# A change to a kernel

A Trainium2 kernel in Tile. Each change is traced through the code before it is run; then its result is given, and at the end why.

## The inputs

From the reference program:

~~~python
D_MODEL = 1024
BATCH = 1
SEQ = 1024
DEPTH = 1
ML_WIDTH = D_MODEL
ML_HEADS = 4
ML_HEAD_DIM = ML_WIDTH // ML_HEADS
ML_CHUNK = 128
CONV_WIDTH = 5
DA_WIDTH = D_MODEL
DA_HEADS = 8
DA_V_DIM = DA_WIDTH // DA_HEADS
DA_QK_DIM = DA_V_DIM // 2
Q_BLOCK = 128
ROPE_THETA = 10000.0
NORM_EPS = 1e-6
SEG_SIZES = (ML_WIDTH,) * 5 + (4 * ML_HEADS,) + (DA_WIDTH,) * 4 + (D_MODEL,) * 2
PROJ_WIDTH = sum(SEG_SIZES)
kernel_name = "hybrid_mlstm_diffattn_gated_block"
_drawn_inputs = setup_inputs
def setup_inputs(seed: int = 0) -> dict:
    key = jax.random.key(seed)
    ks = jax.random.split(key, 14)
    f32 = jnp.float32
    x = jax.random.normal(ks[0], (BATCH, SEQ, D_MODEL), f32)
    positions = (jnp.arange(SEQ, dtype=jnp.int32)[None, :]
                 + jax.random.randint(ks[1], (BATCH, 1), 0, 1024, dtype=jnp.int32))
    norm_g = 1.0 + 0.02 * jax.random.normal(ks[2], (DEPTH, D_MODEL), f32)
    w_in = jax.random.normal(ks[3], (DEPTH, D_MODEL, PROJ_WIDTH), f32) * D_MODEL ** -0.5
    zeros_h = jnp.zeros((ML_HEADS,), f32)
    f_off = jnp.linspace(3.0, 6.0, ML_HEADS, dtype=f32)
    gate_offsets = jnp.stack([zeros_h, f_off, zeros_h, f_off])
    ml_gate_b = 0.1 * jax.random.normal(ks[4], (DEPTH, 4, ML_HEADS), f32) + gate_offsets[None]
    ml_conv_w = jax.random.normal(ks[5], (DEPTH, CONV_WIDTH, 2 * ML_WIDTH), f32) * CONV_WIDTH ** -0.5
    ml_norm_g = 1.0 + 0.02 * jax.random.normal(ks[6], (DEPTH, ML_HEADS, ML_HEAD_DIM), f32)
    da_lambda = 0.1 * jax.random.normal(ks[7], (DEPTH, 4, DA_QK_DIM), f32)
    da_subln_g = 1.0 + 0.02 * jax.random.normal(ks[8], (DEPTH, DA_V_DIM), f32)
    gate_b = 0.02 * jax.random.normal(ks[9], (DEPTH, 2, D_MODEL), f32)
    w_branch_a = jax.random.normal(ks[10], (DEPTH, ML_WIDTH, D_MODEL), f32) * ML_WIDTH ** -0.5
    w_branch_b = jax.random.normal(ks[11], (DEPTH, DA_WIDTH, D_MODEL), f32) * DA_WIDTH ** -0.5
    w_out = jax.random.normal(ks[12], (DEPTH, D_MODEL, D_MODEL), f32) * D_MODEL ** -0.5
    final_g = 1.0 + 0.02 * jax.random.normal(ks[13], (D_MODEL,), f32)
    return {"x": x, "positions": positions, "norm_g": norm_g, "w_in": w_in,
            "ml_gate_b": ml_gate_b, "ml_conv_w": ml_conv_w, "ml_norm_g": ml_norm_g,
            "da_lambda": da_lambda, "da_subln_g": da_subln_g, "gate_b": gate_b,
            "w_branch_a": w_branch_a, "w_branch_b": w_branch_b, "w_out": w_out,
            "final_g": final_g}
def setup_inputs(seed=0):
    import zlib
    import numpy as np
    out = dict(_drawn_inputs(seed))
    spreads = {}
    factors = {'norm_g': 4.497, 'ml_norm_g': 8.0, 'da_subln_g': 8.0, 'gate_b': 8.0, 'final_g': 2.741}
    for name, (base, spread) in spreads.items():
        noise = np.random.default_rng([zlib.crc32(name.encode()), seed]).standard_normal(out[name].shape)
        drawn = base * np.exp(spread * noise) if base else spread * noise
        out[name] = __import__('jax').numpy.asarray(drawn.astype(out[name].dtype))
    for name, factor in factors.items():
        out[name] = (out[name] * factor).astype(out[name].dtype)
    return out
~~~

## The kernel

This version passes the check below. Parts that the changes do not touch are left out, as marked.

~~~python
import numpy as np
import concourse.bass as bass
import concourse.tile as tile
from concourse import mybir
from concourse.masks import make_identity
F32 = mybir.dt.float32
F32R = mybir.dt.float32r
I32 = mybir.dt.int32
AF = mybir.ActivationFunctionType
ALU = mybir.AluOpType
AX = mybir.AxisListType
S = 1024
D = 1024
EPS = 1e-6
NH_A, DH = 4, 256
NH_B = 8
L = 256
NC = S // L
NB = L // 128
LAMBDA_INIT = 0.8 - 0.6 * float(np.exp(-0.0))
OFF = dict(aq=0, ak=1024, av=2048, ao=3072, az=4096, ag=5120, bq=5136, bk=6160, bv=7184, bz=8208, ga=9232, gb=10256)
PI = float(np.pi)
def two_pi_parts():
    full = 2.0 * np.pi
    p1 = np.floor(full * 2.0 ** 9) / 2.0 ** 9
    p2 = np.floor((full - p1) * 2.0 ** 21) / 2.0 ** 21
    p3 = float(np.float32(full - p1 - p2))
    return float(p1), float(p2), p3
INF = 1.0e9
FILL = (2, 0, 0, 0, 0, 0, 0, 3, 3, 1, 1, 0, 1, 0)
MM = 0.214
TP = 0.109
LAG = dict(Th=2.5, Sh=1.7, PVh=4.9, Mh=8.3, Fh=4.5, qk=5.3, T=6.8, PV=3.9, M=0.3, F=1.4, TTh=2.0, TT=1.8, POh=1.0,
           PO=1.5, Wh=2.4, W=22.0, STh=2.1, ST=4.9, th=1.7, t=4.5, aq=1.4, outh=8.1, out=30.4, G=3.9)
class Unit:
    __slots__ = ("cost", "fn", "keys", "tag", "hold", "name", "after", "lane")
    def __init__(self, cost, fn, keys=(), tag=None, hold=0.0, name=None, after=(), lane=0):
        self.cost, self.fn, self.keys = cost, fn, keys
        self.tag, self.hold, self.name, self.after, self.lane = tag, hold, name, after, lane
def wide(t):
    return t.rearrange("p k e -> p (k e)").rearrange("p (k e) -> p k e", e=256)
class Weaver:
    def __init__(self):
        self.now, self.free, self.ends, self.banks, self.out, self.coming = 0.0, {}, {}, {}, [], set()
    def ready(self, u):
        t = 0.0
        for n, d in u.after:
            t = max(t, self.ends.get(n, INF if n in self.coming else 0.0) + d)
        if u.tag:
            held = sorted(self.free.get(u.tag, []))
            n = self.banks.get(u.tag, 1)
            if len(held) >= n:
                t = max(t, held[-n])
        return t
    def put(self, u):
        self.now = max(self.now, self.ready(u)) + u.cost
        if u.tag:
            self.free[u.tag] = (self.free.get(u.tag, []) + [self.now + u.hold])[-8:]
        if u.name:
            self.ends[u.name] = self.now
        self.out.append(u)
    def add(self, *units):
        for u in units:
            self.put(u)
    def weave(self, *lists):
        lanes = {}
        for i, un in enumerate(lists):
            total, c = sum(u.cost for u in un) or 1.0, 0.0
            for u in un:
                lanes.setdefault((i, u.lane), []).append((c / total, u))
                c += u.cost
        self.coming = {u.name for un in lists for u in un if u.name}
        heads = list(lanes.values())
        while heads:
            best = min(heads, key=lambda l: (max(self.ready(l[0][1]), self.now), l[0][0]))
            u = best.pop(0)[1]
            self.put(u)
            self.coming.discard(u.name)
            heads = [l for l in heads if l]
class Block:
    def __init__(self, tc, A):
        self.tc, self.nc, self.A = tc, tc.nc, A
        nc = self.nc
        self.v, self.a, self.p, self.t, self.q = nc.vector, nc.scalar, nc.gpsimd, nc.tensor, nc.sync
        self.wt = {}
        self.raws = {}
        for n in ("w1", "w2", "wy", "wr"):
            setattr(self, n, _Late(self, "_" + n))
        self.gc = {}
    def mm(self, out, pairs):
        n = len(pairs)
        for i, (l, r) in enumerate(pairs):
            self.t.matmul(out, lhsT=l, rhs=r, start=(i == 0), stop=(i == n - 1))
    def tr(self, out, in_):
        k = in_.shape[0]
        self.t.transpose(out, in_, self.ident[0:k, 0:k])
    def rsqrt(self, pool, ssq, scale, bias, name, bufs=1):
        shp = list(ssq.shape)
        t = lambda n: pool.tile(shp, F32, name=f"{name}_{n}", tag=f"rsq{n}{shp[1]}", bufs=bufs)
        val, y, w = t("v"), t("y"), t("w")
        if isinstance(bias, float):
            self.v.tensor_scalar(out=val, in0=ssq, scalar1=scale, scalar2=bias, op0=ALU.mult, op1=ALU.add)
        else:
            self.v.scalar_tensor_tensor(out=val, in0=ssq, scalar=scale, in1=bias, op0=ALU.mult, op1=ALU.add)
        self.p.tensor_tensor(out=y, in0=val, in1=self.mhalf[:, 0:shp[1]], op=ALU.pow)
        self.v.tensor_tensor(out=w, in0=y, in1=y, op=ALU.mult)
        self.v.tensor_tensor(out=w, in0=w, in1=val, op=ALU.mult)
        self.v.tensor_scalar(out=w, in0=w, scalar1=-0.5, scalar2=1.5, op0=ALU.mult, op1=ALU.add)
        self.v.tensor_tensor(out=y, in0=y, in1=w, op=ALU.mult)
        return y
    def col_src(self, key):
        kind = key[0]
        if kind == "w_in":
            return self.A["w_in"][0][:, key[1]:key[1] + 128]
        return self.A[kind][0][:, key[1]:key[1] + 128]
    def load_raw(self, key):
        if key in self.raws:
            return self.raws[key]
        raw = self.wpool.tile([128, 8, 128], F32, name="raw", tag="raw")
        if key[0] == "ag":
            src = self.A["w_in"][0][:, OFF["ag"]:OFF["ag"] + 16]
            self.q.dma_start(out=raw[:, :, 0:16], in_=src.rearrange("(k p) e -> p k e", p=128))
        elif key[0] in ("av", "bv"):
            o = OFF[key[0]] + 256 * key[1]
            src = self.A["w_in"][0][512 * key[2]:512 * key[2] + 512, o:o + 256]
            self.q.dma_start(out=wide(raw), in_=src.rearrange("(k p) e -> p k e", p=128))
        else:
            self.q.dma_start(out=raw, in_=self.col_src(key).rearrange("(k p) e -> p k e", p=128))
        self.raws[key] = raw
        return raw
    def load_w(self, key):
        if key in self.wt:
            return
        wH = self.wpool.tile([128, 8, 128], F32R, name="wH", tag="wH")
        wL = self.wpool.tile([128, 8, 128], F32R, name="wL", tag="wL")
        wHf = wH.bitcast(F32)
        if key[0] == "rope":
            _, h, half = key
            for i, seg in enumerate(("bq", "bk")):
                raw = self.load_raw(("w_in", OFF[seg] + h * 128))
                src = raw.rearrange("p k (j t i) -> p k j t i", j=2, t=2)[:, :, :, half, :]
                c = slice(64 * i, 64 * i + 64)
                vw = lambda x: x[:, :, c].rearrange("p k (j i) -> p k j i", j=2)
                self.a.copy(vw(wH), src)
                self.p.tensor_tensor(out=vw(wL), in0=src, in1=vw(wHf), op=ALU.subtract)
        elif key[0] == "ag":
            raw = self.load_raw(key)[:, :, 0:16]
            self.p.memset(wHf[:, :, 16:32], 0.0)
            self.a.copy(wH[:, :, 0:16], raw)
            self.p.tensor_tensor(out=wH[:, :, 32:48], in0=raw, in1=wHf[:, :, 0:16], op=ALU.subtract)
            del self.raws[key]
        else:
            raw = self.load_raw(key)
            self.a.copy(wH, raw)
            self.p.tensor_tensor(out=wL, in0=raw, in1=wHf, op=ALU.subtract)
            del self.raws[key]
        self.wt[key] = (wH, wL)
    def run(self, units):
        order = []
        for u in units:
            for k in u.keys:
                if k not in order:
                    order.append(k)
        last = {}
        for i, u in enumerate(units):
            for k in u.keys:
                last[k] = i
        nxt = 0
        for i, u in enumerate(units):
            if u.keys:
                need = max(order.index(k) for k in u.keys) + 1
                while nxt < len(order) and (nxt <= need or nxt == need + 1 and len(self.wt) < 3):
                    self.load_w(order[nxt])
                    nxt += 1
            u.fn()
            for k in u.keys:
                if last[k] == i:
                    del self.wt[k]
    PIECES = 8
    def proj(self, key, half, done, H=None, name=None):
        box = {}
        step = 24 // self.PIECES
        def piece(i):
            if i == 0:
                box["ps"] = self.psA.tile([128, 512], F32, name="pj", tag="pj", bufs=2)
            ps, (wH, wL) = box["ps"], self.wt[key]
            rows = H or (lambda k: (self.hH[half][:, k, :], self.hL[half][:, k, :]))
            for n in range(i * step, (i + 1) * step):
                k, m = n // 3, n % 3
                rH, rL = rows(k)
                l, r = ((wH, rH), (wH, rL), (wL, rH))[m]
                self.t.matmul(ps, lhsT=l[:, k, :], rhs=r, start=(n == 0), stop=(n == 23))
            if i == self.PIECES - 1:
                done(ps)
        un = [Unit(MM * step, lambda i=i: piece(i), (key,)) for i in range(self.PIECES)]
        un[-1].name = name
        return un
    def v_units(self, seg, n, done, after=()):
        box = {}
        def piece(s2, g):
            if g == 0:
                box["ps"] = self.psA.tile([128, 2, 256], F32, name="pj", tag="pj", bufs=2)
            ps = box["ps"]
            i, kh, k0 = g // 4, (g // 2) % 2, 2 * (g % 2)
            wH, wL = (wide(x) for x in self.wt[(seg, n, kh)])
            s = 2 * s2 + i
            c = slice((s % 4) * 128, (s % 4) * 128 + 128)
            for k in range(k0, k0 + 2):
                hH, hL = (x[s // 4][:, 4 * kh + k, c] for x in (self.hH, self.hL))
                for m, (l, r) in enumerate(((hH, wH), (hL, wH), (hH, wL))):
                    self.t.matmul(ps[:, i, :], lhsT=l, rhs=r[:, k, :], start=(kh == 0 and k == 0 and m == 0),
                                  stop=(kh == 1 and k == 3 and m == 2))
            if g == 7:
                done(s2, ps)
        return [Unit(6 * TP, lambda s2=s2, g=g: piece(s2, g), ((seg, n, (g // 2) % 2),), after=after)
                for s2 in range(4) for g in range(8)]
    def bank(self, tag, shape=(128, 512)):
        return self.psB.tile(list(shape), F32, name=tag, tag=tag, bufs=self.banks[tag])
    def load_small(self, pool):
        A, q, cp = self.A, self.a, self.const
        self.posi = pool.tile([8, 128], I32, name="posi")
        q.dma_start(out=self.posi, in_=A["positions"].rearrange("o (t c) -> (o t) c", c=128))
        self.inv = pool.tile([128, 32], F32, name="inv")
        q.dma_start(out=self.inv, in_=A["inv_freq"].broadcast_to([128, 32]))
        self.gin = pool.tile([8, 128], F32, name="gin")
        q.dma_start(out=self.gin, in_=A["norm_g"].rearrange("o (t c) -> (o t) c", c=128))
    def load_rest(self, pool):
        A, q, cp = self.A, self.q, self.const
        self.rows = rows = pool.tile([105, 128], F32, name="rows")
        q.dma_start(out=rows[0:16], in_=A["gate_b"].rearrange("o g (t c) -> (o g t) c", c=128))
        q.dma_start(out=rows[16:24], in_=A["ml_norm_g"].rearrange("o n (t c) -> (o n t) c", c=128))
        q.dma_start(out=rows[24:104], in_=A["ml_conv_w"].rearrange("o j (t c) -> (o j t) c", c=128))
        q.dma_start(out=rows[104:105], in_=A["da_subln_g"])
        self.lp = pool.tile([128, 4, 64], F32, name="lp")
        q.dma_start(out=self.lp, in_=A["da_lambda"].rearrange("o g c -> o (g c)").broadcast_to([128, 256])
                    .rearrange("p (g c) -> p g c", g=4))
        self.bias16 = cp.tile([16, 1], F32, name="bias16")
        q.dma_start(out=self.bias16, in_=A["ml_gate_b"].rearrange("o g (n u) -> (o g n) u", u=1))
    def norm_gain(self):
        ps = self.bank("T")
        self.tr(ps[:, 0:8], self.gin)
        self.g_in = self.const.tile([128, 8], F32, name="g_in")
        self.v.tensor_copy(self.g_in, ps[:, 0:8])
    def params(self):
        v, cp = self.v, self.const
        ps = self.bank("T")
        self.tr(ps[:, 0:105], self.rows)
        cols = cp.tile([128, 105], F32, name="cols")
        v.tensor_copy(cols, ps[:, 0:105])
        self.gbh = cp.tile([128, 16], F32, name="gbh")
        v.tensor_scalar(out=self.gbh, in0=cols[:, 0:16], scalar1=0.5, scalar2=None, op0=ALU.mult)
        self.mlg = cp.tile([128, 8], F32, name="mlg")
        v.tensor_scalar(out=self.mlg, in0=cols[:, 16:24], scalar1=0.25, scalar2=None, op0=ALU.mult)
        self.conv = cols[:, 24:104]
        self.subln = cols[:, 104:105]
    def load_x(self, pool, half):
        if half == 0:
            self.xs = []
        for i in range(4 * half, 4 * half + 4):
            t = pool.tile([128, D], F32, name=f"x{i}")
            self.q.dma_start(out=t, in_=self.A["x"][0][i * 128:(i + 1) * 128, :])
            self.xs.append(t)
    def norm_x(self, pool, i):
        x = self.xs[i]
        ssq = pool.tile([128, 1], F32, name="ssqx", bufs=2)
        sq = pool.tile([128, D], F32, name="sq", bufs=2)
        self.a.activation(out=sq, in_=x, func=AF.Square, accum_out=ssq)
        rs = self.rsqrt(pool, ssq, 1.0 / D, EPS, f"rs{i}", bufs=2)
        self.v.tensor_scalar(out=x, in0=x, scalar1=rs[:, 0:1], scalar2=None, op0=ALU.mult)
    def transpose_block(self, i):
        if i == 0:
            pj = [self.psA.tile([128, 512], F32, name="pj", tag="pj", bufs=2) for _ in range(2)]
            self.xps = pj + [self.bank("T") for _ in range(6)]
        for k in range(8):
            self.tr(self.xps[k][:, i * 128:(i + 1) * 128], self.xs[i][:, k * 128:(k + 1) * 128])
    def transpose_x(self, k):
        ps = self.bank("T")
        for i in range(4):
            self.tr(ps[:, i * 128:(i + 1) * 128], self.xs[4 + i][:, k * 128:(k + 1) * 128])
        self.split_h(1, k, ps)
    def split_h(self, half, k, ps):
        g = self.g_in[:, k:k + 1]
        self.a.mul(self.hH[half][:, k, :], ps, g)
        self.v.scalar_tensor_tensor(out=self.hL[half][:, k, :], in0=ps, scalar=g,
                                    in1=self.hH[half][:, k, :].bitcast(F32), op0=ALU.mult, op1=ALU.subtract)
    def lam(self, pool):
        v, a = self.v, self.a
        lp = self.lp
        pr = pool.tile([128, 2, 64], F32, name="pr")
        v.tensor_tensor(out=pr, in0=lp[:, 0::2, :], in1=lp[:, 1::2, :], op=ALU.mult)
        sm = pool.tile([128, 2], F32, name="sm")
        v.tensor_reduce(out=sm, in_=pr, axis=AX.X, op=ALU.add)
        v_e = pool.tile([128, 2], F32, name="v_e")
        a.activation(out=v_e, in_=sm, func=AF.Exp)
        self.nlam = self.const.tile([128, 1], F32, name="nlam")
        v.scalar_tensor_tensor(out=self.nlam, in0=v_e[:, 1:2], scalar=-LAMBDA_INIT, in1=v_e[:, 0:1],
                               op0=ALU.add, op1=ALU.subtract)
    def angles(self, pool):
        v, a = self.v, self.a
        posf = pool.tile([8, 128], F32, name="posf")
# ... lines 301 to 303 left out
        pos = pool.tile([128, 8], F32, name="pos")
        v.tensor_copy(pos, ps[:, 0:8])
        t3 = lambda n: pool.tile([128, 8, 32], F32, name=n)
# ... lines 307 to 327 left out
        scol = pool.tile([128, 1], F32, name="scol")
# ... lines 329 to 332 left out
        for src in (cs, sn):
            rep = pool.tile([128, 8, 4, 32], F32, name="rep", bufs=2)
            v.tensor_copy(rep, src.unsqueeze(2).broadcast_to([128, 8, 4, 32]))
            self.reps.append(rep)
    def tables(self, i, g):
        if g == 0:
            t = self.tab.tile([128, S], F32, name=("cosT", "sinT")[i])
            setattr(self, ("cosT", "sinT")[i], t)
        dst = getattr(self, ("cosT", "sinT")[i])
        ps = self.bank("T")
        for k in range(4):
            self.tr(ps[:, k * 128:(k + 1) * 128], self.reps[i][:, 4 * g + k].rearrange("p a b -> p (a b)"))
        self.v.tensor_scalar(out=dst[:, g * 512:(g + 1) * 512], in0=ps, scalar1=self.scol[:, 0:1], scalar2=None, op0=ALU.mult)
    def ml_gates(self):
        A, v, a, p, q = self.A, self.v, self.a, self.p, self.q
        cp, pool = self.const, self.w2
        X = {}
        def load():
            X["hm"] = hm = pool.tile([128, 8, DH], F32, name="hm", tag="hm", bufs=1)
            X["sm"] = sm = pool.tile([128, S], F32, name="gb0", tag="gb0", bufs=1)
            X["slots"] = [hm[0:64, i, 0:L] for i in range(8)]
            X["used"] = 0
        def small(w):
            X["used"] += w
            return X["sm"][0:64, X["used"] - w:X["used"]]
        def products(half, part):
            if part == 0:
                X["ps"] = self.psA.tile([128, 512], F32, name="pj", tag="pj", bufs=2)
            if half == 0 and part == 0:
                X["gts"] = self.wpool.tile([128, 8, 128], F32, name="gts", tag="raw").rearrange("p k e -> p (k e)")[0:16]
# ... lines 363 to 374 left out
        def rows():
            gd = self.dram.tile([16, S], F32, name="gd")
# ... lines 377 to 407 left out
            gg = self.dram.tile([2, 4 * NC, L], F32, name="gg")
# ... lines 409 to 454 left out
        def columns():
            for nm, src in X["out"].items():
# ... lines 457 to 459 left out
                dst = cp.tile([128, 4 * NC, NB, 2], F32, name="gc_" + nm)
# ... lines 461 to 466 left out
            self.dec = cp.tile([128, 2, 32], F32, name="dec128")
# ... lines 468 to 473 left out
    def gate_units(self, seg, i):
        key = ("w_in", OFF[seg] + 128 * i)
        idx = (0 if seg == "ga" else 8) + i
        def done(half, ps):
            t = self.wpool.tile([128, 512], F32, name="gt", tag="gt")
            self.a.activation(out=t, in_=ps, func=AF.Tanh, scale=0.5, bias=self.gbh[:, idx:idx + 1])
            self.q.dma_start(out=self.tg[seg][i][:, half * 512:(half + 1) * 512], in_=t)
        return sum((self.proj(key, half, lambda ps, half=half: done(half, ps)) for half in range(2)), [])
    def da_proj(self, h, st):
        A, v, a, p, q = self.A, self.v, self.a, self.p, self.q
# ... lines 484 to 486 left out
        def first(half, pa):
            c = slice(half * 512, (half + 1) * 512)
            m = [w1.tile([128, 512], F32, name=f"m{i}", tag=f"m{i}", bufs=1) for i in range(2)]
            st["m"] = m
            v.tensor_tensor(out=m[0], in0=pa, in1=self.cosT[:, c], op=ALU.mult)
            v.tensor_tensor(out=m[1], in0=pa, in1=self.sinT[:, c], op=ALU.mult)
        def second(half, pb):
            c = slice(half * 512, (half + 1) * 512)
            if half == 0:
                st["k"] = w1.tile([128, 2, S], F32R, name="kst", tag="kst", bufs=2)
            qH = w1.tile([128, 2, 512], F32R, name="qH", tag="qH", bufs=3)
            qL = w1.tile([128, 2, 512], F32R, name="qL", tag="qL", bufs=3)
            st["q", half] = (qH, qL)
            m = st["m"]
            hl = w1.tile([128, 4, 512], F32R, name="hl", tag="hl", bufs=1)
# ... lines 502 to 508 left out
            dr = self.dram.tile([4, 4, 32, 512], F32, name="stk", tag="stk", bufs=2)
# ... lines 510 to 517 left out
        def zz(half, ps):
            st["g", half] = g = w1.tile([128, 512], F32, name="zg", tag="zg", bufs=2)
            a.activation(out=g, in_=ps, func=AF.Tanh, scale=0.5)
            v.scalar_tensor_tensor(out=g, in0=g, scalar=1.0, in1=ps, op0=ALU.add, op1=ALU.mult)
# ... lines 522 to 526 left out
        for half in range(2):
            z[(half + 1) * self.PIECES - 1].after = ((("G", h - 1, half), LAG["G"]),)
        return qk, z
    def da_v(self, n, sts):
        a, v, w1 = self.a, self.v, self.w1
        def done(s2, ps):
            for i, st in enumerate(sts):
                if s2 == 0:
                    st["v"] = tuple(w1.tile([128, 8, 128], F32R, name=f"v{x}", tag=f"v{x}", bufs=3) for x in "HL")
                vH, vL = (x[:, 2 * s2:2 * s2 + 2, :] for x in st["v"])
                src = ps[:, :, 128 * i:128 * i + 128]
                a.copy(vH, src)
                v.tensor_tensor(out=vL, in0=src, in1=vH.bitcast(F32), op=ALU.subtract)
        return self.v_units("bv", n, done, ((("PV", 2 * n - 2, 3, 1), 0.0),))
    def da_parts(self, h, st):
        v, a, p, q, w1 = self.v, self.a, self.p, self.q, self.w1
        def scores(t, j):
            if t == 0 and j == 0:
                st["Z"] = w1.tile([128, 2, 8], F32, name="Z", tag="Z", bufs=2)
                st["ms"] = w1.tile([128, 8], F32, name="ms", tag="ms", bufs=2)
                st["att"] = w1.tile([128, S], F32, name="att", tag="att", bufs=1)
            qH, qL = st["q", t // 4]
            c = slice((t % 4) * 128, (t % 4) * 128 + 128)
            Z = st["Z"]
# ... lines 551 to 555 left out
            nm = w1.tile([128, 1], F32, name="nm", tag="nm", bufs=3)
            v.tensor_reduce(out=nm, in_=ps, axis=AX.X, op=ALU.max, negate=True)
            e = w1.tile([128, S], F32, name=f"e{j}", tag=f"e{j}", bufs=2 if j == 0 else 1)
            a.activation(out=e, in_=ps, func=AF.Exp, bias=nm[:, 0:1], accum_out=Z[:, j, t:t + 1])
            st["e", j] = e
            if j == 1:
                e0 = st["e", 0]
                r = w1.tile([128, 1], F32, name="r", tag="r", bufs=1)
# ... lines 564 to 567 left out
        def transposes(t, g):
            pt = st["p", t]
            s = slice((t % 2) * 128, (t % 2) * 128 + 128)
            if t % 2 == 0:
                st["pT", t // 2, g] = (w1.tile([128, 4, 256], F32R, name="pH", tag="pH", bufs=2),
                                       w1.tile([128, 4, 256], F32R, name="pL", tag="pL", bufs=2))
            pH, pL = st["pT", t // 2, g]
            ps = self.bank("T", (128, 4, 128))
            for i in range(4):
                self.tr(ps[:, i, :], pt[:, (4 * g + i) * 128:(4 * g + i + 1) * 128])
            a.copy(pH[:, :, s], ps)
            v.tensor_tensor(out=pL[:, :, s], in0=ps, in1=pH[:, :, s].bitcast(F32), op=ALU.subtract)
        def pv(t2, g):
            vH, vL = st["v"]
            if g == 0:
                st["pv"] = self.bank("PV")
            ps = st["pv"]
            pH, pL = st.pop(("pT", t2, g))
            for i in range(4):
                k = 4 * g + i
                for m, (l, r) in enumerate(((vH, pH), (vH, pL), (vL, pH))):
                    self.t.matmul(ps[:, 0:256], lhsT=l[:, k, :], rhs=r[:, i, :], start=(k == 0 and m == 0), stop=(k == 7 and m == 2))
            if g == 1:
                a.copy(st["att"][:, t2 * 256:(t2 + 1) * 256], ps[:, 0:256])
        def squares(t2):
# ... lines 593 to 600 left out
            if t2 == 3:
                zz = w1.tile([128, 8], F32, name="zz", tag="zz", bufs=1)
# ... lines 603 to 610 left out
        def finish():
            rs = st["rs"]
            ps = self.bank("PV")
            self.tr(ps[0:8, 0:128], rs)
            rb = w1.tile([128, 512], F32, name="rb", tag="rb", bufs=1)
            rows = rb[0:8, 0:128]
            a.copy(rows, ps[0:8, 0:128])
            st["rsd"] = dr = self.dram.tile([8, 128], F32, name="rsd", tag="rsd", bufs=2)
            q.dma_start(out=dr, in_=rows)
            st["rb"] = rb
            spread(0)
        def spread(half):
            src = st["rsd"][4 * half:4 * half + 4].rearrange("(o t) c -> o (t c)", o=1).broadcast_to([128, 512])
            q.dma_start(out=st["rb"], in_=src)
        def scale(half):
            g = st["g", half]
            v.scalar_tensor_tensor(out=g, in0=g, scalar=self.subln, in1=st["rb"], op0=ALU.mult, op1=ALU.mult)
            q.dma_start(out=self.yb[h][:, half * 512:(half + 1) * 512], in_=g)
            if half == 0:
                st["rb"] = w1.tile([128, 512], F32, name="rb", tag="rb", bufs=1)
                spread(1)
        return dict(
            S=lambda t, j: Unit(4 * MM, lambda: scores(t, j), tag="S", hold=LAG["Sh"], name=("S", h, t, j), after=((("qk", h), LAG["qk"]),)),
            T=lambda t, g: Unit(4 * TP, lambda: transposes(t, g), tag="T", hold=LAG["Th"], name=("T", h, t, g),
                                after=((("S", h, t, 1), LAG["T"]),)),
            PV=lambda t2, g: Unit(12 * TP, lambda: pv(t2, g), tag="PV" if g == 0 else None, hold=LAG["PVh"], name=("PV", h, t2, g),
                                  after=((("T", h, 2 * t2 + 1, g), LAG["PV"]),)),
            M=lambda t2: Unit(2 * TP, lambda: squares(t2), tag="PV", hold=LAG["Mh"], name=("M", h, t2),
                              after=((("PV", h, t2, 1), LAG["M"]), (("z", h if t2 == 3 else -1), 0.0))),
            G=lambda half: Unit(0.0, lambda: scale(half), name=("G", h, half)),
            F=lambda: Unit(TP, finish, tag="PV", hold=LAG["Fh"], after=((("M", h, 3), LAG["F"]),)))
    @staticmethod
    def da_cycle(cur, prev, t):
        before = cur if t > 0 else prev
        un = []
        if cur:
            un.append(cur["S"](t, 0))
        own = cur if t >= 4 else prev
        if own and t % 2 == 0:
            un.append(own["M"]((t // 2 - 2) % 4))
        if prev and t in (4, 5):
            un.append(prev["G"](t - 4))
        own = cur if t >= 3 else prev
        pair = ((t - 1) // 2 - 1) % 4
        if own and t % 2 == 1:
            un += [own["PV"](pair, 0), own["PV"](pair, 1)]
        if before:
            un.append(before["T"]((t - 1) % 8, 0))
        if cur:
            un.append(cur["S"](t, 1))
        if prev and t == 3:
            un.append(prev["F"]())
        if before:
            un.append(before["T"]((t - 1) % 8, 1))
        return un
    def ml_proj(self, n, st):
        v, a, p, q, w2 = self.v, self.a, self.p, self.q, self.w2
        def qk(seg, i, half, ps):
            if half == 0:
                raw = w2.tile([128, S + 4], F32, name="cin", tag="cin", bufs=1)
# ... lines 671 to 673 left out
                if i == 0:
                    st[seg] = tuple(w2.tile([128, 2, S], F32R, name=f"{seg}{x}", tag=f"{seg}{x}", bufs=1) for x in "HL")
# ... lines 676 to 680 left out
            if seg == "ak":
                acc = w2.tile([128, S], F32, name="acc", tag="acc", bufs=2)
                st["kf", i] = acc
            else:
                acc = w2.tile([128, 8, DH], F32, name="hm", tag="hm", bufs=1).rearrange("p a b -> p (a b)")[:, 0:S]
# ... lines 686 to 689 left out
            th = w2.tile([128, S], F32, name="th", tag="th", bufs=1)
# ... lines 691 to 695 left out
        def vv(s2, ps):
            if s2 == 0:
                st["v"] = tuple(w2.tile([128, 8, DH + 2], F32R, name=f"v{x}", tag=f"v{x}", bufs=1) for x in "HL")
                p.memset(st["v"][0][:, :, DH:DH + 2].bitcast(F32), 1.0)
                p.memset(st["v"][1][:, :, DH:DH + 2].bitcast(F32), 0.0)
            vH, vL = st["v"]
            o = lambda x: x[:, 2 * s2:2 * s2 + 2, 0:DH]
            a.copy(o(vH), ps)
            v.tensor_tensor(out=o(vL), in0=ps, in1=o(vH).bitcast(F32), op=ALU.subtract)
        def oo(i, half, ps):
            if half == 0:
                st["g", i] = w2.tile([128, S], F32, name="gA", tag="gA", bufs=2)
            a.activation(out=st["g", i][:, half * 512:(half + 1) * 512], in_=ps, func=AF.Tanh, scale=0.5)
        def zz(i, half, ps):
            g = st["g", i][:, half * 512:(half + 1) * 512]
            tz = self.wpool.tile([128, 512], F32, name="tz", tag="gt")
            a.activation(out=tz, in_=ps, func=AF.Tanh, scale=0.5)
            v.scalar_tensor_tensor(out=tz, in0=tz, scalar=1.0, in1=ps, op0=ALU.add, op1=ALU.mult)
            v.scalar_tensor_tensor(out=g, in0=g, scalar=1.0, in1=tz, op0=ALU.add, op1=ALU.mult)
# ... lines 715 to 727 left out
    def ml_core(self, n, st):
# ... lines 729 to 732 left out
        def prep():
            st["gb"] = []
            for d in range(2):
                t = w2.tile([128, S], F32, name=f"gb{d}", tag=f"gb{d}", bufs=1)
                q.dma_start(out=t, in_=self.gg[d, n * NC:(n + 1) * NC, :].rearrange("(o c) t -> o (c t)", o=1)
                            .broadcast_to([128, S]))
                st["gb"].append(t)
            st["ssq"] = w2.tile([128, 8], F32, name="ssq", tag="ssq", bufs=2)
        def weigh(c, d):
            kH = w2.tile([128, NB, DH], F32R, name="kwH", tag="kwH", bufs=1)
            kL = w2.tile([128, NB, DH], F32R, name="kwL", tag="kwL", bufs=1)
# ... lines 744 to 752 left out
            if both and d == 1:
                if c == NC - 2:
                    loc["kn"] = w2.tile([128, NC - 2, NB, DH], F32, name="kn", tag="th", bufs=1)
# ... lines 756 to 762 left out
        def state(c, d, i):
            vH, vL = st["v"]
            kH, kL = loc["kw"]
            to = c + 1 if d == 0 else c - 1
            prev = loc.get(("C", d, c))
            if i == 0:
                loc["C", d, to] = w2.tile([128, 2, DH + 2], F32, name=f"C{d}", tag=f"C{d}", bufs=2 if d == 0 else 3)
            C = loc["C", d, to]
# ... lines 771 to 776 left out
            self.mm(ps[:, 0:DH + 2], pairs)
            if prev is None:
                v.tensor_copy(C[:, i, :], ps[:, 0:DH + 2])
            else:
                v.scalar_tensor_tensor(out=C[:, i, :], in0=prev[:, i, :], scalar=self.dec[:, d, row(c):row(c) + 1],
                                       in1=ps[:, 0:DH + 2], op0=ALU.mult, op1=ALU.add)
        def split(c):
            for d in range(2):
                if (d, c) in ((0, 0), (1, NC - 1)):
                    continue
                C = loc["C", d, c]
                CH = w2.tile([128, 2, DH + 2], F32R, name=f"CH{d}", tag=f"CH{d}", bufs=1)
                CL = w2.tile([128, 2, DH + 2], F32R, name=f"CL{d}", tag=f"CL{d}", bufs=1)
                a.copy(CH, C)
                p.tensor_tensor(out=CL, in0=C, in1=CH.bitcast(F32), op=ALU.subtract)
                loc["CS", d] = (CH, CL)
        def t_tile(c, b):
            tt = c * NB + b
            if tt == 0:
                split(0)
                st["h"] = w2.tile([128, 8, DH], F32, name="hm", tag="hm", bufs=1)
# ... lines 798 to 808 left out
            for d in dirs:
                CH, CL = loc["CS", d]
# ... lines 811 to 814 left out
            den = w2.tile([128, 2], F32, name="den", tag="den", bufs=2)
            Ws = []
            for d in range(2):
                lo, hi = (0, (b + 1) * 128) if d == 0 else (b * 128, L)
                W = w2.tile([128, L], F32, name=f"W{d}", tag=f"W{d}", bufs=2)
# ... lines 820 to 823 left out
                sg = 1 if d == 0 else -1
                p.affine_select(out=dg, in_=dg, pattern=[[-sg, 128]], compare_op=ALU.is_ge, fill=0.0, base=0,
                                channel_multiplier=sg)
                v.scalar_tensor_tensor(out=W[:, lo:hi], in0=S_ps[:, lo:hi], scalar=1.0 / 64.0, in1=W[:, lo:hi],
# ... lines 828 to 830 left out
            t2 = lambda nm: w2.tile([128, 2], F32, name=nm, tag=nm, bufs=2)
# ... lines 832 to 857 left out
        def transposes(tt):
            Wc = loc.pop(("W", tt))
            pt = self.bank("T", (128, 4, 128))
            for i in range(NB):
                self.tr(pt[:, i, :], Wc[:, i * 128:(i + 1) * 128])
            WH = w2.tile([128, NB, 128], F32R, name="WH", tag="WH", bufs=2)
            WL = w2.tile([128, NB, 128], F32R, name="WL", tag="WL", bufs=2)
            a.copy(WH, pt[:, 0:NB])
            v.tensor_tensor(out=WL, in0=pt[:, 0:NB], in1=WH.bitcast(F32), op=ALU.subtract)
            loc["WT", tt] = (WH, WL)
        def pv(tt):
            vH, vL = st["v"]
            WH, WL = loc.pop(("WT", tt))
# ... lines 871 to 878 left out
            sq = w2.tile([128, DH], F32, name="sqh", tag="sqh", bufs=1)
# ... lines 880 to 884 left out
        def out(i, half):
            ps = self.bank("T")
            for k in range(4):
                self.tr(ps[:, k * 128:(k + 1) * 128], st["h"][:, 4 * half + k, i * 128:(i + 1) * 128])
            g = st["g", i]
            c = slice(half * 512, (half + 1) * 512)
            v.scalar_tensor_tensor(out=g[:, c], in0=ps, scalar=self.mlg[:, 2 * n + i:2 * n + i + 1], in1=g[:, c],
                                   op0=ALU.mult, op1=ALU.mult)
            if half == 1:
                q.dma_start(out=self.ya[2 * n + i], in_=g)
        TT = lambda t: Unit(2 * TP, lambda: transposes(t), tag="T", hold=LAG["TTh"], name=("TT", n, t), lane="P",
                            after=((("t", n, t), LAG["TT"]),))
        PO = lambda t: Unit(6 * TP, lambda: pv(t), tag="PO", hold=LAG["POh"], name=("PO", n, t), lane="P",
                            after=((("TT", n, t), LAG["PO"]),))
        def W_(c, d):
            kept = d == 0 and 0 < c < NC - 1
            return Unit(0.0 if kept else 4 * TP, lambda: weigh(c, d), tag=None if kept else "T", hold=LAG["Wh"],
                        name=("W", n, c, d), lane="W",
                        after=((("ak", n), LAG["W"]), (("t", n, c * NB - 1 if d == 0 else -1), 0.0)))
        ST = lambda c, d, i: Unit(6 * TP, lambda: state(c, d, i), tag="T", hold=LAG["STh"], lane="W",
# ... lines 905 to 910 left out
            un.append(Unit(18 * TP, lambda c=c, b=b: t_tile(c, b), tag="I", hold=LAG["th"], name=("t", n, tt), lane="t",
                           after=((("aq", n), LAG["aq"]), (("ST", n, c - 1, 0), LAG["t"]), (("ST", n, c + 1, 1), LAG["t"]),
                                  (("TT", n, tt - 2), 0.0), (("ST", n, c if b == NB - 1 else -1, 0), 0.0))))
# ... lines 914 to 919 left out
                un.append(PO(tt - 1))
            if fwd:
                un += [ST(c, 0, 0), ST(c, 0, 1)]
        tail = [TT(7), PO(7)]
        late = [Unit(4 * TP, lambda i=i, half=half: out(i, half), tag="T", hold=LAG["outh"], after=((("PO", n, 7), LAG["out"]),))
                for i in range(2) for half in range(2)]
        return un, tail, late
    def load_y(self, src, i, slot):
        raw = self.wy.tile([128, S], F32, name="yraw", tag="yraw", bufs=2)
        self.q.dma_start(out=raw, in_=src[i])
        h, l = slot("H"), slot("L")
        self.a.copy(h, raw)
        self.v.tensor_tensor(out=l, in0=raw, in1=h.bitcast(F32), op=ALU.subtract)
        return h, l
    def slot(self, which, dt=F32R):
        pool, bufs = {"yb": (self.wy, 16), "mb": (self.wy, 8), "r": (self.wr, 16)}[which]
        return pool.tile([128, S], dt, name="sl_" + which, tag=which, bufs=bufs)
    def mix_units(self, seg, st):
        v, a, p, q = self.v, self.a, self.p, self.q
        def start(i):
            t = self.wy.tile([128, S], F32, name="tgl", tag="tgl", bufs=2)
            q.dma_start(out=t, in_=self.tg[seg][i])
            st["tg"] = t
            if seg == "gb":
                st["m", i] = self.slot("mb", F32)
            else:
                w = "r" if i < 4 else "mb" if i < 7 else "yb"
                st["mix", i] = (self.slot(w), self.slot(w))
        def done(i, half, ps):
            c = slice(half * 512, (half + 1) * 512)
            t, m = st["tg"][:, c], st["m", i][:, c]
            if seg == "gb":
                v.scalar_tensor_tensor(out=m, in0=t, scalar=1.0, in1=ps, op0=ALU.add, op1=ALU.mult)
                return
            v.scalar_tensor_tensor(out=t, in0=t, scalar=1.0, in1=ps, op0=ALU.add, op1=ALU.mult)
            v.tensor_tensor(out=m, in0=m, in1=t, op=ALU.add)
            H, Lo = st["mix", i]
            a.mul(H[:, c], m, 0.5)
            v.scalar_tensor_tensor(out=Lo[:, c], in0=m, scalar=0.5, in1=H[:, c].bitcast(F32), op0=ALU.mult, op1=ALU.subtract)
        w = "w_branch_b" if seg == "gb" else "w_branch_a"
        un = []
        for i in range(8):
            un.append(Unit(0.0, lambda i=i: start(i)))
            for half in range(2):
                c = slice(half * 512, (half + 1) * 512)
                un += self.proj((w, 128 * i), half, lambda ps, i=i, half=half: done(i, half, ps),
                                lambda k, c=c: (st[seg, k][0][:, c], st[seg, k][1][:, c]))
        return un
    def load_wo(self, k, st, which):
        row = self.A["w_out"][0][k * 128:(k + 1) * 128, :]
        flat = lambda t: t.rearrange("p k e -> p (k e)")
        if which == "w":
            raw, h, l = (flat(self.wpool.tile([128, 8, 128], dt, name=f"wo{n}", tag=n))
                         for n, dt in (("raw", F32), ("wH", F32R), ("wL", F32R)))
        else:
            raw = self.wy.tile([128, D], F32, name="yraw", tag="yraw", bufs=2)
            h, l = self.slot(which), self.slot(which)
        self.q.dma_start(out=raw, in_=row)
        st["wo", k] = (h, l)
        for c in (slice(0, 512), slice(512, 1024)):
            self.a.copy(h[:, c], raw[:, c])
            self.v.tensor_tensor(out=l[:, c], in0=raw[:, c], in1=h[:, c].bitcast(F32), op=ALU.subtract)
    def out_units(self, st):
        v, a, p, q, A = self.v, self.a, self.p, self.q, self.A
        def begin():
            st["fg"] = self.slot("yb", F32)
            q.dma_start(out=st["fg"], in_=A["final_g"].rearrange("(o d) -> o d", o=1).broadcast_to([128, D]))
        def load(t):
            x = self.wy.tile([128, D], F32, name="xr", tag="tgl", bufs=2)
            q.dma_start(out=x, in_=A["x"][0][t * 128:(t + 1) * 128, :])
            st["x", t] = x
            st["ssq", t] = self.wy.tile([128, 3], F32, name="ssqo", tag="ssqo", bufs=2)
        cuts = lambda t: (0, 512, 1024) if t < 7 else (0, 512, 768, 1024)
        def piece(t, i, g):
            if i == 0 and g == 0 and t + 1 < 8:
                load(t + 1)
            s = slice(t * 128, (t + 1) * 128)
            ct = cuts(t)
            c, n = slice(ct[i], ct[i + 1]), len(ct) - 1
            if g == 0:
                st["ps"] = self.psA.tile([128, 512], F32, name="pj", tag="pj", bufs=2)
            ps = st["ps"][:, 0:ct[i + 1] - ct[i]]
            for k in range(2 * g, 2 * g + 2):
                (mH, mL), (h, l) = st["mix", k], st["wo", k]
                for m, (x, y) in enumerate(((mH, h), (mH, l), (mL, h))):
                    self.t.matmul(ps, lhsT=x[:, s], rhs=y[:, c], start=(k == 0 and m == 0), stop=(k == 7 and m == 2))
            if g < 3:
                return
            x, ssq = st["x", t], st["ssq", t]
            v.tensor_tensor(out=x[:, c], in0=ps, in1=x[:, c], op=ALU.add)
            sq = self.wy.tile([128, D], F32, name="sqo", tag="yraw", bufs=2)
            a.activation(out=sq[:, c], in_=x[:, c], func=AF.Square, accum_out=ssq[:, i:i + 1])
            fg = st["fg"]
            if i == 0:
                v.tensor_tensor(out=x[:, c], in0=x[:, c], in1=fg[:, c], op=ALU.mult)
            if i == n - 2:
                part = self.wy.tile([128, 1], F32, name="part", tag="part", bufs=2)
                v.tensor_reduce(out=part, in_=ssq[:, 0:n - 1], axis=AX.X, op=ALU.add)
                v.tensor_scalar(out=part, in0=part, scalar1=1.0 / D, scalar2=EPS, op0=ALU.mult, op1=ALU.add)
                st["part"] = part
            if i == n - 1:
                rs = self.rsqrt(self.wy, ssq[:, i:i + 1], 1.0 / D, st["part"], "ro")
                h = slice(512, 1024)
                a.mul(x[:, 0:512], x[:, 0:512], rs[:, 0:1])
                q.dma_start(out=A["out"][0][s, 0:512], in_=x[:, 0:512])
                v.scalar_tensor_tensor(out=x[:, h], in0=x[:, h], scalar=rs[:, 0:1], in1=fg[:, h], op0=ALU.mult, op1=ALU.mult)
                q.dma_start(out=A["out"][0][s, h], in_=x[:, h])
        un = [Unit(0.0, begin), Unit(0.0, lambda: load(0))]
        for t in range(8):
            for i in range(len(cuts(t)) - 1):
                un += [Unit(6 * MM, lambda t=t, i=i, g=g: piece(t, i, g)) for g in range(4)]
        return un
    def build(self):
        tc = self.tc
        opened = {}
        def enter(name, attr, **k):
            def f():
                cm = tc.tile_pool(name=name, bufs=1, reuse_waits="tile", **k)
                setattr(self, "_" + attr, cm.__enter__())
                setattr(self, attr, _Late(self, "_" + attr))
                opened[name] = cm
            setattr(self, attr, _Late(self, "_" + attr))
            return Unit(0.0, f)
        def banks(name, **b):
            e = enter(name, "psB", space=bass.MemoryType.PSUM)
            return Unit(0.0, lambda: (setattr(self, "banks", b), e.fn()))
        def leave(*names):
            return Unit(0.0, lambda: [opened.pop(name).__exit__(None, None, None) for name in names])
        do = lambda f, cost=0.0: Unit(cost, f)
        pool = lambda *x, **k: tc.tile_pool(*x, **k)
        with pool(name="const", bufs=1) as self.const, \
                pool(name="dram", bufs=1, space=bass.MemoryType.DRAM) as self.dram, \
                pool(name="psA", bufs=1, space=bass.MemoryType.PSUM) as self.psA, \
                pool(name="wts", bufs=1) as wp, \
                tc.manual_schedule(engines={mybir.EngineType.PE}):
            self.wpool = _Pool(wp, dict(raw=2, wH=3, wL=3, gt=1))
            dt = lambda n: [self.dram.tile([128, S], F32, name=f"{n}{i}") for i in range(8)]
            self.tg = {"ga": dt("tga"), "gb": dt("tgb")}
            self.ya, self.yb = dt("ya"), dt("yb")
            self.ident = self.const.tile([128, 128], F32, name="ident")
            make_identity(self.nc, self.ident)
            self.mhalf = self.const.tile([128, 8], F32, name="mhalf")
            self.v.memset(self.mhalf, -0.5)
            gq = [("gb", i) for i in range(8)] + [("ga", i) for i in range(8)]
            fill = lambda m: sum((self.gate_units(*gq.pop(0)) for _ in range(m)), [])
            def begin():
                self.hH = [self.hpool.tile([128, 8, 512], F32R, name=f"hH{i}") for i in range(2)]
                self.hL = [self.hpool.tile([128, 8, 512], F32R, name=f"hL{i}") for i in range(2)]
                keys = [g[0].keys[0] for g in (g0, g1)]
                self.load_x(self.p0, 0)
                self.load_small(self.p0)
                self.load_raw(keys[0])
                self.load_raw(keys[1])
                self.load_rest(self.p0)
                self.load_x(self.p0, 1)
                self.norm_gain()
                for i in range(4):
                    self.norm_x(self.p0, i)
                self.load_w(keys[0])
            sts = [dict() for _ in range(NH_B)]
            stm = [dict() for _ in range(NH_A)]
            st3 = {}
            w = Weaver()
            w.add(enter("h", "hpool", side="right"), enter("tab", "tab"), enter("p0", "p0"), banks("ps0", T=6), do(begin))
            k = self.PIECES
            g0, g1 = fill(1), fill(1)
            w.add(*[do(lambda i=i: self.transpose_block(i), 8 * TP) for i in range(4)])
            w.add(do(lambda: [self.split_h(0, k, self.xps[k]) for k in range(8)]))
            w.add(do(lambda: ([self.norm_x(self.p0, i) for i in range(4, 8)], self.params())))
            tx = [do(lambda k=k: self.transpose_x(k), 4 * TP) for k in range(8)]
            w.add(*g0[:k], *g1[:k], *tx)
            w.add(do(lambda: (self.angles(self.p0), self.lam(self.p0))), *g0[k:], *g1[k:])
            w.add(*[do(lambda i=i, g=g: self.tables(i, g), 4 * TP) for i in range(2) for g in range(2)])
            w.add(leave("ps0", "p0"), enter("w1", "w1"), banks("ps1", S=2, T=1, PV=1))
            w.banks.update(S=2)
            qk, z = zip(*[self.da_proj(h, sts[h]) for h in range(NH_B)])
            c = len(qk[0]) // 2
            w.add(*qk[0][:c], *z[0], *qk[0][c:], *self.da_v(0, sts[0:2]))
            prev = None
            for h in range(NH_B):
                cur = self.da_parts(h, sts[h])
                main = sum((self.da_cycle(cur, prev, t) for t in range(8)), [])
                ahead = qk[h + 1] if h + 1 < NH_B else []
                if h + 1 == NH_B:
                    nxt = fill(FILL[h]) + z[h]
                elif h % 2 == 1:
                    nxt = ahead + self.da_v((h + 1) // 2, sts[h + 1:h + 3]) + fill(FILL[h])
                else:
                    nxt = z[h - 1] + ahead + fill(FILL[h]) + z[h] if h else ahead + fill(FILL[0])
                w.weave(main, nxt)
                prev = cur
            w.weave(sum((self.da_cycle(None, prev, t) for t in range(6)), []), fill(2))
            w.add(leave("ps1", "w1", "tab"))
            w.add(enter("w2", "w2"), banks("ps2", T=2, SS=1, PO=1, I=1))
            w.banks.update(T=2)
            gl, gmm, late = self.ml_gates()
            w.add(*gl, *fill(FILL[9]), *gmm)
            for n in range(NH_A):
                pr, oz = self.ml_proj(n, stm[n])
                core, tail, out = self.ml_core(n, stm[n])
                cut = len(pr) * 2 // 3
                w.weave(late, pr[:cut])
                w.add(*pr[cut:])
                w.weave(core, oz + fill(FILL[10 + n]))
                late = tail + out
            rest = fill(len(gq))
            cut = len(rest) // 4
            w.weave(late, rest[:cut])
            w.add(leave("ps2", "w2"), enter("wy", "wy"))
            yb = lambda x: self.slot("yb")
            loads = [do(lambda k=k: st3.__setitem__(("gb", k), self.load_y(self.yb, k, yb)), 1.0) for k in range(8)]
            w.weave(loads, rest[cut:])
            w.add(leave("h"), enter("wr", "wr", side="right"))
            passB = self.mix_units("gb", st3)
            r = lambda x: self.slot("r")
            loads = [do(lambda k=k: st3.__setitem__(("ga", k), self.load_y(self.ya, k, r)), 1.0) for k in range(4)]
            w.add(*passB[:len(passB) // 2])
            w.weave(loads, passB[len(passB) // 2:])
            w.add(*[do(lambda k=k: st3.__setitem__(("ga", k), self.load_y(self.ya, k, yb))) for k in range(4, 8)])
            passA = self.mix_units("ga", st3)
            loads = [do(lambda k=k: self.load_wo(k, st3, "yb"), 1.0) for k in range(3)]
            k = len(passA) // 2
            w.add(*passA[:k])
            w.weave(loads, passA[k:2 * k - 2 * self.PIECES])
            w.add(*[do(lambda k=k: self.load_wo(k, st3, "w")) for k in (3, 4)])
            w.add(*passA[2 * k - 2 * self.PIECES:])
            w.add(*[do(lambda k=k: self.load_wo(k, st3, "r")) for k in (5, 6, 7)])
            w.add(*self.out_units(st3))
            w.add(leave("wr"), leave("wy"))
            units = w.out
            self.run(units)
class _Pool:
    def __init__(self, pool, bufs):
        self.pool, self.bufs = pool, bufs
    def tile(self, shape, dt, name=None, tag=None):
        return self.pool.tile(shape, dt, name=name, tag=tag, bufs=self.bufs[tag])
class _Late:
    def __init__(self, owner, attr):
        self.owner, self.attr = owner, attr
    def tile(self, *x, **k):
        return getattr(self.owner, self.attr).tile(*x, **k)
_INS = ["x", "positions", "norm_g", "w_in", "ml_gate_b", "ml_conv_w", "ml_norm_g", "da_lambda", "da_subln_g", "gate_b",
        "w_branch_a", "w_branch_b", "w_out", "final_g"]
def kernel(**inputs):
    import concourse.bacc as _bacc
    from concourse.bass_utils import run_bass_kernel_spmd as _run
    nc = _bacc.Bacc("TRN2", target_bir_lowering=False, num_devices=1, dynamic_dma_scratch_size=1024)
    arrays, args = {}, {}
    def add(name, a):
        arrays[f"in_{name}_dram"] = a
        args[name] = nc.dram_tensor(f"in_{name}_dram", a.shape, mybir.dt.from_np(a.dtype), kind="ExternalInput").ap()
    for name in _INS:
        add(name, np.ascontiguousarray(inputs[name]))
    add("inv_freq", (10000.0 ** (-np.arange(0, 64, 2).astype(np.float64) / 64)).astype(np.float32).reshape(1, 32))
    args["out"] = nc.dram_tensor("out_dram", (1, S, D), F32, kind="ExternalOutput").ap()
    with tile.TileContext(nc) as tc:
        Block(tc, args).build()
    r = _run(nc, [arrays], core_ids=[0])
    return r.results[0]["out_dram"]
~~~

## The check

Each version is built for the chip and then run in the instruction-level simulator with its race detector on. The run must end, and the outputs must be finite and agree with the reference within bounds. A version can fail by a data race, a semaphore race, a deadlock, NaN or inf, wrong values, a read of memory that it has not written, or a refusal by the build. The simulator fills memory that was never written with NaN and refuses most reads of bytes that still belong to an earlier tile. Tile gives a tile its slot at its first write; tiles of one tag take their slots in the order in which the code first writes them, while other ready work may be reordered; a deadlock over slots is found when the kernel is built. The race detector takes semaphore waits and drains, with what follows from them, as order. Queue order serves between TensorE's matmuls and transposes, except in the row-tile case below; on another engine it does not order a compute instruction's write after an earlier compute instruction's read, whatever the distance. It also counts as data races, when nothing orders them, two engines on one PSUM bank and 32-partition quadrant, reads included; two matmuls from different row tiles of one tiling mode into one bank and quadrant; and two Pool instructions in which different Q7 cores both read or both write the same 16 partitions, the cores being counted from each operand's start partition. A wait on an engine's compute instruction covers its earlier compute instructions. Most reads of SBUF or PSUM bytes last written under another tensor's name are refused, padding included.

## Change 1, to the kernel above

~~~diff
--- before.py
+++ after.py
@@ -27,7 +27,7 @@
     p3 = float(np.float32(full - p1 - p2))
     return float(p1), float(p2), p3
 INF = 1.0e9
-FILL = (2, 0, 0, 0, 0, 0, 0, 3, 3, 1, 1, 0, 1, 0)
+FILL = (2, 0, 0, 0, 0, 0, 0, 3, 2, 0, 1, 0, 1, 0)
 MM = 0.214
 TP = 0.109
 LAG = dict(Th=2.5, Sh=1.7, PVh=4.9, Mh=8.3, Fh=4.5, qk=5.3, T=6.8, PV=3.9, M=0.3, F=1.4, TTh=2.0, TT=1.8, POh=1.0,
@@ -1108,7 +1108,10 @@
                     nxt = z[h - 1] + ahead + fill(FILL[h]) + z[h] if h else ahead + fill(FILL[0])
                 w.weave(main, nxt)
                 prev = cur
-            w.weave(sum((self.da_cycle(None, prev, t) for t in range(6)), []), fill(2))
+            end = sum((self.da_cycle(None, prev, t) for t in range(6)), [])
+            w.weave(end[:-3], fill(FILL[8]))
+            more, c = fill(1), self.PIECES // 2
+            w.add(*more[:c], end[-3], *more[c:2 * c], end[-2], *more[2 * c:3 * c], end[-1], *more[3 * c:])
             w.add(leave("ps1", "w1", "tab"))
             w.add(enter("w2", "w2"), banks("ps2", T=2, SS=1, PO=1, I=1))
             w.banks.update(T=2)
~~~

### Trace

1. The diff by hunk.
 - `FILL`: index 8 goes 3→2, index 9 goes 1→0. It sets how many `gate_units` are popped from `gq` at each place.
 - Tail of attention: the single `w.weave(..., fill(2))` becomes a weave of `end[:-3]` with `fill(FILL[8])`, then one `fill(1)` split around `end[-3]`, `end[-2]`, `end[-1]`. It touches `pj` banks, the `PV` bank, tags `rb`, `zg`, `gt`, `raw`, `wH`, `wL`. The name `c` is rebound.

2. Is every gate block still produced once? Old pops: `g0`, `g1` = 2, `FILL[0]` 2, `FILL[7]` 3, literal 2, `FILL[9]` 1, `FILL[10..13]` 1+0+1+0 = 2; total 12, so `rest` has 4. Old `FILL[8]` was never read, because h stops at 7. New: 2+2+3+2+1+0+2 = 12, and `rest` has 4 again. `gq.pop(0)` keeps the order, so the same blocks go to later places, and all `tg` tiles are written before the mix phase.

3. What are the last three entries of `end`? With `cur=None`: t=0 gives M(2), T(7,0), T(7,1), as `before` is `prev` only at t=0. t=1: `pair = (0//2-1)%4 = 3`, so PV(3,0), PV(3,1). t=2: M(3). t=3: F. t=4: G(0). t=5: G(1). Nine entries; `end[:-3]` is M2 to M3, and then F, G0, G1. None is lost or doubled, and F precedes G0 precedes G1.

4. Is the split of `more` complete? `fill(1)` is 2 halves × 8 pieces = 16 units and `c` = 4: slices 0–3, 4–7, 8–11, 12–15. Each half's chain runs n = 0..23 with `start=(n == 0)` and `stop=(n == 23)`. F falls after piece 3 of half 0, G0 after piece 7, G1 after piece 11 (piece 3 of half 1).

5. Can F spoil the open accumulation? F does `ps = self.bank("PV")` and transposes into `ps[0:8, 0:128]`. `pj` lies in `psA` with 2 slots, S takes 2 × 2 banks, T 1, PV 1: eight banks, all separate tiles. The Trainium skill's PSUM page limits the clearing of written-bits to the output's own bank, so the `pj` sums survive. G0 and G1 issue no printed TensorE work.

6. Can the fixed PE order stall for ever? F's transpose needs `rs`, built from `squares(3)`, whose unit M3 is in the weave and hence earlier. M3 names `("z", 7)`, placed in the h=7 weave. `PV` has one slot: M3's bank must be released before F, by readers that need no later matmul in the printed lines. The `pj` slot of `more` half 0 needs earlier `done` calls, an activation into `gt` and a DMA. No dependence on a later PE instruction appears.

7. Is `rb` (bufs=1) used safely? `finish` writes rows, sends them to `rsd`, and `spread(0)` fills all 128 partitions. `scale(0)` reads `rb`, then takes the next `rb` and loads half 1; `scale(1)` reads that. The order of first writes is unchanged, and G1 precedes `leave("ps1", "w1", "tab")`.

8. Weight slots: does moving one gate block overrun three `wH` slots? At the key of `more` (index p), `need = p+1` loads up to p+1, and p+2 only with `len(self.wt) < 3`. That holds p, ag and the following projection key. At ag, p has been deleted, so at most three live again. Each `raw` is freed by an ACT copy and a Pool subtract.

9. `gts` also takes a `raw` slot (of 2). Formerly one gate block ran between `gl` and `gmm`, fetching another raw; now the next projection key starts after `gmm`. That asks for no more from `raw` while `gts` may live. The bodies of `products`, `rows` and `columns` are partly left out; the printed lines show nothing there reading the removed block's tiles.

10. Names: `c` was last used for `qk[0][:c]`, already evaluated; the later `mix_units` `c` is local to it. `more` and `end` are new and shadow nothing used later. `Weaver.coming` is empty after the weave, so `add` never meets INF.

11. Weighing: the change redistributes identical work. The riskiest place is F's transpose within an open `pj` chain, closed by `self.bank("PV")` lying in another bank; next is the `gts`/`raw` rotation. The forecast is a pass, with some doubt over the unseen gate lines.

Verdict before the run: it passes the check (chance of passing: 91 in 100).

### Result

The version passed the check.

## Why change 1 passed

A near version deadlocked:

~~~text
DeadlockException: Deadlock detected!
Tile wH_637 (needed by I-641, InstTensorCopy from kernel.py::154) is waiting for a slot of tag 'wH' (without tag= or offset=, a tile's tag is its name) of pool 'wts' (bufs=3); all of that tag's slots are held by wH_214, wH_372, wH_602.
Tile raw_829 (needed by I-830, InstDMACopy from kernel.py::126) is waiting for a slot of tag 'raw' (without tag= or offset=, a tile's tag is its name) of pool 'wts' (bufs=2); all of that tag's slots are held by raw_639, raw_692.
If the tiles on a line above must be live at the same time, raise bufs= for their tag or give some of them another tag.
  line 1178, in kernel: with tile.TileContext(nc) as tc:
~~~

From that version to this one:

~~~diff
--- before.py
+++ after.py
@@ -28,5 +28,5 @@
     return float(p1), float(p2), p3
 INF = 1.0e9
-FILL = (2, 0, 0, 0, 0, 0, 0, 3, 3, 0, 1, 0, 1, 0)
+FILL = (2, 0, 0, 0, 0, 0, 0, 3, 2, 0, 1, 0, 1, 0)
 MM = 0.214
 TP = 0.109
@@ -1111,6 +1111,6 @@
             end = sum((self.da_cycle(None, prev, t) for t in range(6)), [])
             w.weave(end[:-3], fill(FILL[8]))
-            g0, k = fill(1), self.PIECES // 2
-            w.add(*g0[:k], end[-3], *g0[k:2 * k], end[-2], *g0[2 * k:3 * k], end[-1], *g0[3 * k:])
+            more, c = fill(1), self.PIECES // 2
+            w.add(*more[:c], end[-3], *more[c:2 * c], end[-2], *more[2 * c:3 * c], end[-1], *more[3 * c:])
             w.add(leave("ps1", "w1", "tab"))
             w.add(enter("w2", "w2"), banks("ps2", T=2, SS=1, PO=1, I=1))
~~~

The place that could break is a name read late. `begin` holds `keys = [g[0].keys[0] for g in (g0, g1)]`, but runs only inside `self.run(units)`, after the rest of `build` has assigned its names. The code's rule is that a closure reads its variable when called. Here the tail block is `more, c = fill(1), self.PIECES // 2`, so `g0` still names the first gate block and `keys[0]` is the first key used.

The near version wrote `g0, k = fill(1), self.PIECES // 2`. `begin` then loaded the late block's weight at the start, and `run` deletes a key from `self.wt` only after its last unit. One of three `wH` slots was therefore held until the end of attention. The two versions also differ in `FILL[8]`, 3 against 2, but that only sets how many gate blocks run after the last head, far behind the place where the build stuck.

The message fits: wH_214 is likely that early load; wH_372 and wH_602 are likely the two rope keys of head 0. wH_637, at `self.a.copy(wH, raw)`, is likely the `z[0]` key. `qk[0][:c], *z[0], *qk[0][c:]` appears to need both rope keys again after `z[0]`, and TensorE follows written order, so `z[0]` waits for slots that free only later. raw_829, in the `bv` load, backs up behind it. With `g0` intact, the two rope keys and `z[0]` fit in three slots.

On a chip. No chip run of this version is shown, and a pass in the simulator leaves that open.

The trace in hindsight. The forecast was right. One remark in step 2 is false: not all moved blocks go to later places, because the block that ran between `gl` and `gmm` now runs earlier, before `leave("ps1", "w1", "tab")`; its count of 12 and 4 is unaffected. Step 10 came closest to the decisive point: `more` and `end` are new names. It did not mention that `begin` reads `g0` and `g1` when run, so the hazard the names avoid was never stated. Step 8 counted slots around `more` and `ag` correctly, but not at the start, where the near version stuck. Recounts hold: 12 blocks popped and 4 left, nine entries in `end`, 16 units cut at 4, 8 and 12. Step 5's two banks per `S` tile, step 6's M3 chain and step 9's `gts` lifetime rest partly on left-out lines; the pass settles those doubts for the build and simulator only.

To carry over. When a change assigns a name in a function that builds deferred closures, check every closure that reads that name at run time; here a reused `g0` would preload the wrong weight and pin one of three `wH` slots.
